# A change to a kernel

A Trainium2 kernel in raw Bass. Each change is traced through the code before it is run; then its result is given, and at the end why.

## The inputs

From the reference program:

~~~python
D_MODEL = 1024
BATCH = 1
SEQ = 2048
DEPTH = 1
DEC_BATCH = 8
DEC_SEQ = 16
PAST_LEN = 128
CHUNK = 64
D_MIX = D_MODEL
D_A = D_MIX // 2
D_B = D_MIX - D_A
N_GROUPS_A = 4
GROUP_DIM_A = D_A // N_GROUPS_A
GMLP_CHUNK = 128
N_HEADS_B = 8
HEAD_DIM_B = D_B // N_HEADS_B
LEFT_CHUNKS = 8
BAND = (LEFT_CHUNKS + 1) * CHUNK
MAX_REL = 128
N_REL = 2 * MAX_REL + 1
D_IN = 3 * D_A + 4 * D_B
ALPHA = (2 * DEPTH) ** 0.25
BETA = (8 * DEPTH) ** -0.25
LN_EPS = 1e-5
kernel_name = "hybrid_gmlp_bandattn_stream_step"
_drawn_inputs = setup_inputs
def setup_inputs(seed: int = 0) -> dict:
    key = jax.random.key(seed)
    ks = jax.random.split(key, 13)
    kv_past = min(LEFT_CHUNKS * CHUNK, PAST_LEN)
    def nrm(k, shape):
        return jax.random.normal(k, shape, jnp.float32)
    return {
        'x_prompt': nrm(ks[0], (BATCH, SEQ, D_MODEL)),
        'x_sample': nrm(ks[1], (DEC_BATCH, DEC_SEQ, D_MODEL)),
        'cache_k': nrm(ks[2], (DEPTH, DEC_BATCH, kv_past, N_HEADS_B, HEAD_DIM_B)),
        'cache_v': nrm(ks[3], (DEPTH, DEC_BATCH, kv_past, N_HEADS_B, HEAD_DIM_B)),
        'w_in': nrm(ks[4], (DEPTH, D_MODEL, D_IN)) * (D_MODEL ** -0.5),
        'w_sgu': nrm(ks[5], (DEPTH, N_GROUPS_A, GMLP_CHUNK, GMLP_CHUNK)) * (GMLP_CHUNK ** -0.5),
        'b_sgu': 1.0 + 0.1 * nrm(ks[6], (DEPTH, N_GROUPS_A, GMLP_CHUNK)),
        'ln_v_g': 1.0 + 0.1 * nrm(ks[7], (DEPTH, D_A)),
        'ln_v_b': 0.02 * nrm(ks[8], (DEPTH, D_A)),
        'rel_bias': 0.2 * nrm(ks[9], (DEPTH, N_HEADS_B, N_REL)),
        'w_out': nrm(ks[10], (DEPTH, D_MIX, D_MODEL)) * (D_MIX ** -0.5 * BETA),
        'ln_g': 1.0 + 0.1 * nrm(ks[11], (DEPTH, D_MODEL)),
        'ln_b': 0.02 * nrm(ks[12], (DEPTH, D_MODEL)),
    }
def setup_inputs(seed=0):
    import zlib
    import numpy as np
    out = dict(_drawn_inputs(seed))
    spreads = {}
    factors = {'b_sgu': 4.051, 'ln_v_b': 2.957, 'rel_bias': 8.0, 'ln_b': 2.906}
    for name, (base, spread) in spreads.items():
        noise = np.random.default_rng([zlib.crc32(name.encode()), seed]).standard_normal(out[name].shape)
        drawn = base * np.exp(spread * noise) if base else spread * noise
        out[name] = __import__('jax').numpy.asarray(drawn.astype(out[name].dtype))
    for name, factor in factors.items():
        out[name] = (out[name] * factor).astype(out[name].dtype)
    return out
~~~

## The kernel

This version passes the check below. Parts that the changes do not touch are left out, as marked.

~~~python
import numpy as np
import concourse.bass as bass
from concourse import mybir
from contextlib import ExitStack
P = 128
D = 1024
KC = D // P
HK = KC // 2
SEQ = 2048
SB, SN = 8, 16
T = SEQ + SB * SN
TILES = T // P
PTILES = SEQ // P
GRP = 4
HD = 64
HEADS = 8
PAST = 128
SKEYS = PAST + SN
WIN = 640
CLIP = 128
REL = 6 * P
KEEP = 512
NEAR = 320
ALPHA = 2.0 ** 0.25
EPS = 1e-5
QSCALE = -(HD ** -0.5)
MASKED = 3.0e38
KR = 6
TAIL = 4
IDLE_PRODUCTS = 8
HALF_S = SB * SN // 2
ORDER = np.concatenate([np.arange(0, 1536), np.arange(SEQ, SEQ + HALF_S), np.arange(1536, SEQ),
                        np.arange(SEQ + HALF_S, T)])
PASSES = 2
WIDTH = [512, 576]
SPLIT = [1, 2]
BLOCK_AT = [(0, 512), (1024, 1600)]
BLOCK_TILE = [(0, 4), (8, 12)]
PAIRS = [("u", 0), ("za", 0), ("u", 2), ("za", 2), ("k", 0), ("k", 2), ("q", 0), ("q", 2), ("z", 0), ("z", 2)]
NP = len(PAIRS)
OPS = 7
ALL_PAIRS = PASSES * NP
SUM_OF = [0, 2, 0, 1, 0, 3, 2]
FINAL = [(0, 0), (1, 1), (1, 0), (0, 1)]
COPY_OF = [0, 2, 2, 1]
KO = [0, 1, 2, 3, 4, 5, 7, 6]
V_MID = 8
V_EARLY = 13
LAG = 4
def tile_seq(kind, t):
    return t if kind == "va" else TILES + 1 + t
def events():
    out = [("va", t) for t in range(TILES)]
    out += [("f", m, p) for m in range(NP) for p in range(OPS)]
    out += [("v", t) for t in range(V_MID)]
    out += [("f", m, p) for m in range(NP, ALL_PAIRS) for p in range(OPS)]
    return out + [("v", t) for t in range(V_MID, TILES)]
EVENTS = events()
DONE = {event: n + 1 for n, event in enumerate(EVENTS)}
def pair_of(m):
    return m // NP, PAIRS[m % NP][0], PAIRS[m % NP][1]
def unit_of(n):
    pas, kind, g0 = pair_of(n // 4)
    dg, tb = FINAL[n % 4]
    return pas, kind, g0 + dg, tb
NUNITS = 4 * ALL_PAIRS
def counted(kinds):
    out = {}
    for n in range(NUNITS):
        if unit_of(n)[1] in kinds:
            out[n] = len(out) + 1
    return out
U_COUNT = counted(("u",))
ZA_COUNT = counted(("za",))
HANDED = counted(("z", "za", "q", "k"))
U_UNITS = list(U_COUNT)
def stores():
    place, count, turn = {}, [0] * 4, 0
    def staged(event, slots, each):
        place[event] = [(s, count[s]) for s in slots]
        for s in slots:
            count[s] += each
# ... lines 83 to 98 left out
STAGED, STORES = stores()
def k_tail_stores():
    out, count = {}, [0, 0]
    for n in range(NUNITS):
        pas, kind, _, tb = unit_of(n)
        if pas and kind == "k":
            count[n % 2] += 1 + tb
            out[n] = count[n % 2]
    return out, count
KT_AFTER, KT_ALL = k_tail_stores()
def step_builds(step):
    m, p = divmod(step, OPS)
    pas = m // NP
    first, last = pas * NP * OPS, (pas + 1) * NP * OPS
    out = []
    if step - first in FIRST_IN:
        out += [("op", pas * NP, FIRST_IN[step - first])]
    b, p_b = divmod(step - LAG, OPS)
    if step - LAG >= first and b + 1 < (pas + 1) * NP:
        out.append(("op", b + 1, p_b))
    return out + [("piece", pas + 1, j) for j in PIECES_IN.get(last - step, ())]
FIRST_IN = {0: 3, 1: 6}
FIRST_EARLY = [0, 1, 2, 4, 5]
PIECES_IN = {4: (0,), 3: (1,), 2: (2,), 1: (3, 4)}
PIECES_AFTER = [5, 7, 6]
def builds():
    out = [("piece", 0, j) for j in KO]
    for pas in range(PASSES):
        out += [("op", pas * NP, p) for p in FIRST_EARLY]
        for step in range(pas * NP * OPS, (pas + 1) * NP * OPS):
            out += step_builds(step)
        out += [("piece", pas + 1, j) for j in PIECES_AFTER]
    return {what: n + 1 for n, what in enumerate(out)}
BUILT = builds()
X_FIRST = [(kc, p) for kc in range(HK) for p in range(4)]
X_REST = [(kc, p) for p in range(4, OPS) for kc in range(HK)]
X_IN_TILE = [{}, {}]
# ... lines 136 to 138 left out
X_IN_STEP = {step: X_REST[3 * step:3 * step + 3] for step in range(4)}
def x_pieces(pas, kc, p):
    return pas * HK * OPS + (X_FIRST + X_REST).index((kc, p)) + 1
XT_ORDER = [("va", 0, 0), ("va", 1, 0), ("va", 0, 1), ("va", 1, 1)]
XT_ORDER += [("va", t, h) for t in range(2, TILES) for h in range(2)]
XT_ORDER += [("v", t, h) for t in range(TILES) for h in range(2)]
XT_COUNT = {half: n + 1 for n, half in enumerate(XT_ORDER)}
XT_PLACES = 7
def xt_place(kind, t, h):
    if kind == "v" and h == 0 and t in (1, V_MID + 1):
        return 6
    if tile_seq(kind, t) % 2:
        return 2 + h
    return 4 + h if kind == "v" and t > V_MID else h
TOKEN_TILES = [e for e in EVENTS if e[0] in ("va", "v")]
def xt_loads_before(kind, t, h):
    seq = tile_seq(kind, t)
    return sum(tile_seq(*e) % 2 == seq % 2 and tile_seq(*e) < seq for e in TOKEN_TILES)
def xt_user_before(kind, t, h):
    had = [e for e in TOKEN_TILES if xt_place(*e, h) == xt_place(kind, t, h) and tile_seq(*e) < tile_seq(kind, t)]
    return had[-1] if had else None
def tile_number(kind, t):
    return t + 1 + (TILES if kind == "v" else 0)
def key_tiles(t):
    return min(t, 4) + 1
UNITS = [(t, p) for t in range(PTILES) for p in range(GRP)]
NU = len(UNITS)
def turned_copies(u):
    return 3 if key_tiles(UNITS[u][0]) > 4 else 1
def before(count):
    out = [0]
    for u in range(NU):
        out.append(out[-1] + count(u))
    return out
COPIES_BEFORE = before(turned_copies)
TURNED_BEFORE = before(lambda u: 4 if key_tiles(UNITS[u][0]) > 4 else 2)
V_CYCLES = TILES - V_EARLY
CYCLES = V_CYCLES + 2 * TILES
START = [V_CYCLES + 2 * n for n in range(TILES)]
STORE = [START[n] + (3 if n < TILES - TAIL else 2) for n in range(TILES)]
X_LOAD = [V_CYCLES, V_CYCLES] + [STORE[n - 2] for n in range(2, TILES)]
POOL_TILES = TILES - TAIL
SLOTS = 4
WO_IN = {V_CYCLES - 2: [(), (0,)], V_CYCLES - 1: [(1,), (2, 3)], V_CYCLES: [(4, 5), (6, 7)]}
STREAM_IN = [V_CYCLES + 3 + 2 * b for b in range(SB)]
def at_cycle(cycle, later):
    return [b for b in range(SB) if STREAM_IN[b] + later == cycle]
def key_runs(t):
    if t == 2:
        return [(0, 1, 0), (0, 3, P)]
    if t < 4:
        return [(0, t + 1, 0)]
    first = (t - 4) % KR
    n = 2 if KR - first in (1, 2) else 3
    return [(first, n, 512 - n * P), ((first + n) % KR, 5 - n, 512)]
def score_columns(t):
    return (key_runs(t)[0][2], 512 if t == 2 else key_tiles(t) * P)
def skewed(s_skew, heads, queries, past, keys):
    first = WIN - 1 - past
    flat = s_skew.rearrange("h i m -> h (i m)")[heads, first:first + queries * REL]
    return flat.rearrange("h (i m) -> i h m", m=REL)[:, :, 0:keys]
def hybrid_stream_step(nc, x, x_t, x_tiles, w_tok, w_pair, w_o, w_sgu, b_sgu, ln_v_g, ln_v_b, ln_v_cols, rel_rev, ln_g, ln_b,
                       cache_k, cache_v, y_out, v_all, k_tail, gv_out):
    f32, f32r = mybir.dt.float32, mybir.dt.float32r
    ALU = mybir.AluOpType
    ACT = mybir.ActivationFunctionType
    ctx = ExitStack()
    with ctx:
        def dram(name, shape, dt=f32):
            return nc.dram_tensor(name, shape, dt).ap()
        def sem(name):
            return ctx.enter_context(nc.semaphore(name))
# ... lines 211 to 218 left out
        def at(name, offset, shape, dt=f32):
            return nc.alloc_sbuf_tensor_at(name, [P, *shape], dt, offset=base + offset)
# ... lines 221 to 229 left out
        copy_at = 8 * HK * WIDTH[1] * OPS
        copies = [at(f"copy{j}", copy_at + 4 * WIDTH[1] * i, [WIDTH[1]]) for j, i in enumerate((1, 0, 2))]
        s1 = at("s1", copy_at + 8192, [HK, P])
        ring_at = copy_at + 10240
# ... lines 234 to 264 left out
        slab = ctx.enter_context(nc.sbuf_tensor("slab", [P, (here + base - nc.sbuf_base) // 4], f32))
# ... lines 266 to 297 left out
        s_ps = [ctx.enter_context(nc.psum_tensor(f"s_ps{h}", [P, 1024], f32)) for h in range(2)]
        pt_both = ctx.enter_context(nc.psum_tensor("pt_ps", [P, 2, 8, HD], f32))
        oo_ps = ctx.enter_context(nc.psum_tensor("oo_ps", [P, 1024], f32))
# ... lines 301 to 338 left out
        proj_done = sem("proj_done")
        tile_evac = sem("tile_evac")
        copied = sem("copied")
        added = sem("added")
        handed = sem("handed")
        u_gelu = sem("u_gelu")
# ... lines 345 to 413 left out
        FINISHED = counted(("z", "q", "k"))
        LAST_F = DONE["f", ALL_PAIRS - 1, OPS - 1]
        def sum_at(p, pas):
            held = sums[SUM_OF[p]]
            return held[:, 0, 0:WIDTH[0]] if SPLIT[pas] == 1 else held[:, :, 0:WIDTH[pas] // 2]
        def wide(held, pas):
            held = held[:, 0:WIDTH[pas]]
            return held if SPLIT[pas] == 1 else held.rearrange("p (c j) -> p c j", c=2)
        def unit_sum(n):
            pas, kind, _, tb = unit_of(n)
            return u[FINAL[n % 4][0]][tb] if kind == "u" else cs[n % 2]
        def key_slots(rows, i, first, count):
            if first + count <= KR:
                return k[rows, first:first + count, i, :]
            held = k[rows, first, i, :]
            return bass.AP(held.tensor, held.offset, [held.ap[0], [(1 - KR) * 2 * GRP * P, 2], [1, P]])
        def slot(unit, h):
            return (2 * unit + h) % SLOTS
        def out_bank(half):
            return s_ps[0][:, 0:512] if V_CYCLES + half > NU // 2 and half % 2 else out_ps[:]
        def out_free(half):
            return half - 1 if V_CYCLES + half > NU // 2 else half
        def has_fifth(unit):
            return 0 <= unit < NU and key_tiles(UNITS[unit][0]) > 4
        def closes_tile(unit):
            return 0 <= unit < NU and UNITS[unit][1] == GRP - 1
        block = ctx.enter_context(nc.Block())
        @block.sync
        def _(sp):
            def load_xt(kind, t, h):
                had = xt_user_before(kind, t, h)
                if had:
                    if h:
                        sp.wait_ge(proj_done, DONE[had])
                    else:
                        sp.wait_ge(xt_freed, tile_number(*had))
                sp.dma_start(xt_f[xt_place(kind, t, h)][:],
                             x_tiles[t, :, HK * h:HK * h + HK, :]).then_inc(xt_loaded[tile_seq(kind, t) % 2][h], 16)
            def load_xo(a, kc):
                for p, at_k, tb in ((0, kc, 0), (4, kc, 1), (6, HK + kc, 1), (3, HK + kc, 0)):
                    t0 = BLOCK_AT[a][tb]
                    sp.dma_start(xo_f[a][p][:, kc, :], x_t[:, at_k, t0:t0 + WIDTH[a]]).then_inc(xo_loaded[a][kc], 16)
            def store_mix(t):
                sp.wait_ge(mix_copied, t + 1)
                s = STAGED["va", t][0][0]
                held = st[s][:, 0:512].rearrange("p (g t) -> p g t", g=GRP)
                if t < PTILES:
                    t0 = t * P + (HALF_S if t >= 12 else 0)
                    sp.dma_start(s_mix[:, :, t0:t0 + P].rearrange("g c t -> c g t"), held).then_inc(st_stored[s], 16)
                else:
                    for tb in range(2):
                        t0 = BLOCK_AT[1][tb] + KEEP
                        sp.dma_start(s_mix[:, :, t0:t0 + HALF_S].rearrange("g c t -> c g t"),
                                     held[:, :, tb * HALF_S:(tb + 1) * HALF_S]).then_inc(st_stored[s], 16)
            def load_mixb(j):
                pas, _, g, tb = unit_of(U_UNITS[j])
                t0 = BLOCK_AT[pas][tb]
                sp.dma_start(mixb[j % 2][:, 0:WIDTH[pas]], s_mix[g, :, t0:t0 + WIDTH[pas]]).then_inc(mixb_loaded[j % 2], 16)
# ... lines 472 to 495 left out
            def mixb_after(n):
                if n in U_COUNT:
                    j = U_COUNT[n] - 1
                    if j + 2 < len(U_UNITS) and j + 2 not in (8, 9):
                        sp.wait_ge(u_mixed, j + 1)
                        load_mixb(j + 2)
            def store_v(t):
                s = STAGED["v", t][0][0]
                sp.wait_ge(tile_evac, tile_number("v", t))
                sp.dma_start(v_all[t * P:t * P + P, :], st[s][:, 0:512]).then_inc(st_stored[s], 16)
            def load_qk(t):
                sp.dma_start(q[t % 2][:].bitcast(f32), s_q[t].rearrange("c a g j -> c (a g) j")).then_inc(qk_loaded[t % 2], 16)
                sp.dma_start(k[:, t % KR].bitcast(f32), s_k[t].rearrange("c a g j -> c (a g) j")).then_inc(qk_loaded[t % 2], 16)
            def load_v(t):
                s, before = STAGED["v", t][0]
                sp.wait_ge(st_stored[s], 16 * (before + 1))
                sp.dma_start(v[t % KR][:], v_all[t * P:t * P + P, :]).then_inc(v_loaded[t % 2], 16)
            def load_z(t):
                sp.dma_start(z[t % 2][:], s_z[t]).then_inc(z_loaded[t % 2], 16)
            def load_y(n):
                if n >= 2:
                    sp.wait_ge(out_done, 2 * n - 2)
                sp.dma_start(yr[n % 2][:, 0:GRP, :], s_y[n]).then_inc(y_loaded[n % 2], 16)
            def load_x(n):
                if n >= 2:
                    sp.wait_ge(r_stored[n % 2], 16 * (n // 2))
                sp.dma_start(r[n % 2][:], x[n * P:n * P + P, :]).then_inc(r_loaded[n % 2], 16)
            def load_wo(j):
                h, k0 = j // 4, 2 * (j % 4)
                sp.dma_start(wo_raw[h][:, k0:k0 + 2, :], w_o[h, :, k0:k0 + 2, :]).then_inc(wo_loaded[j], 16)
            def load_keys(b):
                sp.dma_start(kt[:, :, 0:PAST], cache_k[b, :, :, :]).then_inc(k_loaded, 16)
            def load_values(b):
                sp.dma_start(vc[:], cache_v[b, :, :]).then_inc(vs_loaded, 16)
                sp.dma_start(vnew[0:SN, :], v_all[SEQ + b * SN:SEQ + b * SN + SN, :]).then_inc(vs_loaded, 16)
# ... lines 531 to 567 left out
            for pas in range(PASSES):
                for m in range(NP * pas, NP * pas + NP):
                    for p in range(OPS):
# ... lines 571 to 585 left out
                        if m == NP * pas + NP - 1 and p == 0:
# ... lines 587 to 591 left out
                            load_xt("v", t + 1, 0)
                sp.wait_ge(added, 4 * NP * (pas + 1) - 1)
                load_xt("v", V_MID * pas + 1, 1)
                store_unit(4 * NP * (pas + 1) - 1)
                if pas == 0:
                    sp.wait_ge(added, 4 * NP)
                    for t in range(V_MID):
                        if t < HK:
# ... lines 600 to 716 left out
        def _(pool):
# ... lines 718 to 729 left out
            def sum_x(a, j):
                kc, i = divmod(j, 4)
                out, first, second = ((1, 4, 0), (2, 6, 1), (4, 6, 4), (5, 3, 2))[i]
                done = 16 * a + j
                if i == 0:
                    pool.wait_ge(xo_loaded[a][kc], 64)
                if done:
                    pool.wait_ge(x_summed, done)
                nc.gpsimd.tensor_tensor(xo_f[a][out][:, kc, :], xo_f[a][first][:, kc, :], xo_f[a][second][:, kc, :],
                                        ALU.subtract).then_inc(x_summed, 1)
# ... lines 740 to 760 left out
            def gate_u(n):
                if n not in U_COUNT:
                    return
                pas, _, _, tb = unit_of(n)
                j = U_COUNT[n] - 1
                held = unit_sum(n)[:, 0:WIDTH[pas]]
                pool.wait_ge(mix_scaled, j + 1)
                pool.wait_ge(u_gelu, j + 1)
                nc.gpsimd.tensor_tensor(held, held, mixb[j % 2][:, 0:WIDTH[pas]], ALU.mult).then_inc(u_mixed, 1)
# ... lines 770 to 829 left out
        def _(act):
            def load_piece(stage, j):
                act.dma_start(wp_raw[:, j, 1, :], w_tok[min(stage, 1), :, j, :]).then_inc(piece_loaded[j], 16)
            def load_block(m, j):
                act.dma_start(blocks[j][:], w_pair[m % NP, j, :, :, :]).then_inc(block_loaded[j], 16)
            def w_high_part(what):
                if what[0] == "piece":
                    _, stage, j = what
                    act.wait_ge(piece_loaded[j], 16 * (stage + 1))
                    nc.scalar.activation(wp[:, j, 0, :], wp_raw[:, j, 1, :], ACT.Copy).then_inc(w_high, 1)
                    return
                _, m, p = what
# ... lines 842 to 847 left out
                if p in (0, 3, 5):
                    act.wait_ge(block_loaded[{0: 0, 3: 1, 5: 3}[p]], 16 * (m + 1))
                else:
                    act.wait_ge(w_summed, 4 * m + {1: 1, 2: 2, 4: 3, 6: 4}[p])
                nc.scalar.activation(wf[:, p, 0], operand[p][:], ACT.Copy).then_inc(w_high, 1)
            def xt_high_part(kind, t, h):
                b = xt_place(kind, t, h)
                act.wait_ge(xt_loaded[tile_seq(kind, t) % 2][h], 16 * (xt_loads_before(kind, t, h) + 1))
                nc.scalar.activation(xt_h[b][:], xt_f[b][:], ACT.Copy).then_inc(xt_high, 1)
            def xo_high_part(a, kc, p):
                if p in (0, 3, 6):
                    act.wait_ge(xo_loaded[a][kc], 64)
                else:
                    act.wait_ge(x_summed, 16 * a + 4 * kc + {1: 1, 2: 2, 4: 3, 5: 4}[p])
                nc.scalar.activation(xo_h[a][p][:, kc, :], xo_f[a][p][:, kc, :], ACT.Copy).then_inc(xo_high, 1)
            def copy_mix(t):
                s, stored = STAGED["va", t][0]
                act.wait_ge(mix_done, t + 1)
                if stored:
                    act.wait_ge(st_stored[s], 16 * stored)
                nc.scalar.activation(st[s][:, 0:512], mix_ps[t % 2], ACT.Copy).then_inc(mix_copied, 1)
            def normalise_va(t):
                act.wait_ge(shift_v_ready, t + 1)
                nc.scalar.activation(st[t % 2][:, 0:512], st[t % 2][:, 0:512], ACT.Identity, bias=shift_v[:],
                                     scale=rstd_v[:]).then_inc(vn_ready, 1)
            def copy_sum(m, p):
                if p not in (0, 2, 4):
                    return
                act.wait_ge(proj_done, DONE["f", m, p])
                if m and p < 4:
                    act.wait_ge(added, 4 * m - 3 if p == 0 else 4 * m)
                pas = m // NP
                nc.scalar.activation(wide(copies[p // 2], pas), sum_at(p, pas), ACT.Copy).then_inc(copied, 1)
            def hand(n):
                pas, kind, g, tb = unit_of(n)
                held = unit_sum(n)[:, 0:WIDTH[pas]]
                act.wait_ge(added, n + 1)
                if kind == "u":
                    nc.scalar.activation(held, held, ACT.Gelu).then_inc(u_gelu, 1)
                    return
                s, stored = STAGED["unit", n][0]
                if stored:
                    act.wait_ge(st_stored[s], 16 * stored)
                out = st[s][:, 0:WIDTH[pas]]
                if kind in ("z", "za"):
                    nc.scalar.activation(out, held, ACT.Tanh, scale=0.5).then_inc(handed, 1)
                    return
                scale = QSCALE if kind == "q" else 1.0
                if pas:
                    nc.scalar.activation((qs if kind == "q" else ks)[:, g, tb * HALF_S:(tb + 1) * HALF_S],
                                         held[:, KEEP:WIDTH[1]], ACT.Copy, scale=scale)
                nc.scalar.activation(out.bitcast(f32r), held, ACT.Copy, scale=scale).then_inc(handed, 1)
            def copy_v(t):
                s, stored = STAGED["v", t][0]
                act.wait_ge(proj_done, DONE["v", t])
                act.wait_ge(st_stored[s], 16 * stored)
                nc.scalar.activation(st[s][:, 0:512], tile_ps[2 * (t % 2)], ACT.Copy).then_inc(tile_evac, 1)
            for j in KO[:2]:
                load_piece(0, j)
            act.wait_ge(const_ready, 2)
            nc.scalar.activation(spare[:], eps[:], ACT.Copy)
            for j in KO[2:]:
                load_piece(0, j)
# ... lines 911 to 941 left out
            for pas in range(PASSES):
                first, last = NP * pas * OPS, NP * (pas + 1) * OPS
                for step in range(first, last):
# ... lines 945 to 957 left out
                    if step == first + 2:
                        act.wait_ge(w_ready, BUILT["op", m, 0])
                        act.wait_ge(w_summed, 4 * m + 3)
                        load_block(m + 1, 0)
                    if p == 5 and m + 2 < ALL_PAIRS and m + 1 < NP * (pas + 1):
                        act.wait_ge(w_ready, BUILT["op", m + 1, 0])
                        act.wait_ge(w_summed, 4 * (m + 1) + 3)
                        load_block(m + 2, 0)
                    if p in (1, 2, 3) and m + 1 < (NP * (pas + 1) if p == 1 else ALL_PAIRS):
                        act.wait_ge(w_ready, BUILT["op", m, {1: 3, 2: 4, 3: 5}[p]])
                        if p == 1:
# ... lines 969 to 1006 left out
            def copy_turned(unit):
# ... lines 1008 to 1010 left out
                if n > 4:
                    act.wait_ge(turned, TURNED_BEFORE[unit] + 2)
                    for half in range(2):
                        held = pt[unit % 2][:, 8:10, HD * half:HD * half + HD]
                        nc.scalar.activation(held, fifth_ps[half].rearrange("p (g t) -> p g t", g=2), ACT.Copy).then_inc(pt_copied, 1)
                act.wait_ge(turned, TURNED_BEFORE[unit + 1])
                if unit == 1:
                    act.wait_ge(ya_full, len(ZA_COUNT))
                m = min(8, 2 * n)
                held = pt[unit % 2][:, 0:m, :].rearrange("p g (h t) -> p h g t", h=2)
                nc.scalar.activation(held, pt_both[:, :, 0:m, :], ACT.Copy).then_inc(pt_copied, 1)
            def exponent(unit, h):
                if not 0 <= unit < NU:
                    return
                n = score_columns(UNITS[unit][0])[1]
                s = slot(unit, h)
                act.wait_ge(biased, 2 * unit + h + 1)
                nc.scalar.activation(prob[s][:, 0:n], prob[s][:, 0:n], ACT.Exp, bias=low[:, s:s + 1], scale=-1.0,
                                     accum_out=den[:, s:s + 1]).then_inc(expd, 1)
            def stream_exponent(b):
                act.wait_ge(s_biased, b + 1)
                nc.scalar.activation(prob_s[:], prob_s[:], ACT.Exp, bias=low[:, SLOTS:SLOTS + 1], scale=-1.0,
                                     accum_out=den[:, SLOTS:SLOTS + 1]).then_inc(s_expd, 1)
            def place_stream(b):
                at_b = slice(b * SN, b * SN + SN)
                if b == 0:
                    act.wait_ge(qd_zero, 1)
                else:
                    act.wait_ge(s_scored, b)
                nc.scalar.activation(kt[:, :, PAST:SKEYS], ks[:, :, at_b], ACT.Copy).then_inc(q_ready, 1)
                nc.scalar.activation(qd[0:HD, :, 0:SN], qs[0:HD, :, at_b], ACT.Copy).then_inc(q_ready, 1)
                nc.scalar.activation(qd[HD:P, :, SN:2 * SN], qs[HD:P, :, at_b], ACT.Copy).then_inc(q_ready, 1)
            def copy_stream(b):
                if b == 0:
                    act.wait_ge(st_stored[0], 16 * STORES[0])
                else:
                    act.wait_ge(s_weighed, b)
                act.wait_ge(s_turned, 2 * (b + 1))
                nc.scalar.activation(pts[:, 0, :], s_ps[0][:, 0:P], ACT.Copy).then_inc(s_copied, 1)
                nc.scalar.activation(pts[0:SN, 1, :], s_ps[0][0:SN, P:2 * P], ACT.Copy).then_inc(s_copied, 1)
            def keep_sums(b):
                if b:
                    act.wait_ge(so_back, b)
                act.wait_ge(s_weighed, b + 1)
                nc.scalar.activation(so[:], o_ps[:, 0:P], ACT.Copy).then_inc(so_kept, 1)
            def y_high_part(n):
                act.wait_ge(y_loaded[n % 2], 16 * (n // 2 + 1))
                if n < PTILES:
                    act.wait_ge(gated, n + 1)
                    nc.scalar.activation(yh[n % 2][:], yr[n % 2][:], ACT.Copy).then_inc(y_high, 1)
                else:
                    act.wait_ge(ys_ready, 2 * SB)
                    nc.scalar.activation(yh[n % 2][:, GRP:KC, :], ysb[:], ACT.Copy)
                    nc.scalar.activation(yh[n % 2][:, 0:GRP, :], yr[n % 2][:, 0:GRP, :], ACT.Copy).then_inc(y_high, 1)
            def centre(n):
                act.wait_ge(shifted, n + 1)
                nc.scalar.activation(r[n % 2][:], r[n % 2][:], ACT.Identity, bias=shift[n % 2][:],
                                     scale=rstd[n % 2][:]).then_inc(centred, 1)
            def high_wo(j):
                h, k0 = j // 4, 2 * (j % 4)
                held = (slice(None), slice(k0, k0 + 2), slice(None))
                act.wait_ge(wo_loaded[j], 16)
                nc.scalar.activation(wo_h[h][held], wo_raw[h][held], ACT.Copy).then_inc(wo_high, 1)
            for cycle in range(CYCLES):
                copy_turned(2 * cycle - 2)
# ... lines 1076 to 1114 left out
        def _(dve):
            def w_low_part(what):
                dve.wait_ge(w_high, BUILT[what])
                if what[0] == "piece":
                    j = what[2]
                    nc.vector.tensor_tensor(wp[:, j, 1, :], wp_raw[:, j, 1, :], wp[:, j, 0, :].bitcast(f32),
                                            ALU.subtract).then_inc(w_ready, 1)
                else:
                    p = what[2]
                    nc.vector.tensor_tensor(wf[:, p, 1], operand[p][:], wf[:, p, 0].bitcast(f32),
                                            ALU.subtract).then_inc(w_ready, 1)
            def xt_low_part(kind, t, h):
                b = xt_place(kind, t, h)
                dve.wait_ge(xt_high, XT_COUNT[kind, t, h])
                nc.vector.tensor_tensor(xt_l[b][:], xt_f[b][:], xt_h[b][:].bitcast(f32),
                                        ALU.subtract).then_inc(xt_ready, 1)
            def xo_low_part(a, kc, p):
                dve.wait_ge(xo_high, x_pieces(a, kc, p))
                dve.wait_ge(x_summed, 16 * a + 4 * kc + 4)
                nc.vector.tensor_tensor(xo_l[a][p][:, kc, :], xo_f[a][p][:, kc, :], xo_h[a][p][:, kc, :].bitcast(f32),
                                        ALU.subtract).then_inc(xo_ready, 1)
            def add_sums(m, p):
                if p < 3:
                    return
                n, pas = 4 * m + p - 3, m // NP
                if n == 4:
                    dve.wait_ge(rel_stored, 32)
                if n == 5:
                    dve.wait_ge(gv_stored, 16)
                if n - 2 in KT_AFTER:
                    dve.wait_ge(kf_stored[n % 2], 16 * KT_AFTER[n - 2])
                dve.wait_ge(proj_done, DONE["f", m, p])
                dve.wait_ge(copied, 3 * m + (1 if p == 3 else 3))
                nc.vector.tensor_tensor(wide(unit_sum(n), pas), sum_at(p, pas) if p != 4 else sum_at(1, pas),
                                        wide(copies[COPY_OF[p - 3]], pas), ALU.add).then_inc(added, 1)
            def finish_unit(n):
                pas, kind, _, tb = unit_of(n)
                if kind == "u":
                    return
                src = unit_sum(n)[:, 0:WIDTH[pas]]
                held = st[STAGED["unit", n][0][0]][:, 0:WIDTH[pas]]
                dve.wait_ge(handed, HANDED[n])
                if kind == "z":
                    nc.vector.scalar_tensor_tensor(out=held, in0=held, scalar=1.0, in1=src, op0=ALU.add,
                                                   op1=ALU.mult).then_inc(finished, 1)
                if kind == "za":
                    nc.vector.scalar_tensor_tensor(out=held, in0=held, scalar=1.0, in1=src, op0=ALU.add,
                                                   op1=ALU.mult).then_inc(za_scaled, 1)
                    dve.wait_ge(za_scaled, ZA_COUNT[n])
                    dve.wait_ge(u_mixed, ZA_COUNT[n])
                    nc.vector.scalar_tensor_tensor(out=held, in0=held, scalar=0.5,
                                                   in1=u[FINAL[n % 4][0]][tb][:, 0:WIDTH[pas]],
                                                   op0=ALU.mult, op1=ALU.mult).then_inc(ya_full, 1)
                if kind in "qk":
                    s_low, stored = STAGED["unit", n][1]
                    if stored:
                        dve.wait_ge(st_stored[s_low], 16 * stored)
                    nc.vector.scalar_tensor_tensor(out=st[s_low][:, 0:WIDTH[pas]].bitcast(f32r), in0=src,
                                                   scalar=QSCALE if kind == "q" else 1.0, in1=held,
                                                   op0=ALU.mult, op1=ALU.subtract).then_inc(finished, 1)
            nc.vector.memset(st[3][:, 0:P], 1.0).then_inc(warm_ready, 1)
            w_low_part(("piece", 0, KO[0]))
# ... lines 1177 to 1301 left out
            def add_stream_bias(b):
                if b == 0:
                    dve.wait_ge(sbias_loaded, 16 * HEADS)
                    dve.wait_ge(st_stored[0], 16 * STORES[0])
                else:
                    dve.wait_ge(s_turned, 2 * b)
                dve.wait_ge(s_scored, b + 1)
                dve.nop(nofuse=True)
                nc.vector.tensor_tensor_reduce(out=prob_s[:], in0=s_ps[0][:, 0:SKEYS], in1=sbias[:], scale=1.0,
                                               scalar=MASKED, op0=ALU.add, op1=ALU.min,
                                               accum_out=low[:, SLOTS:SLOTS + 1]).then_inc(s_biased, 1)
            def normalise(unit, h):
                if not 0 <= unit < NU:
                    return
                t, _ = UNITS[unit]
                lo, n = P if t == 2 else 0, score_columns(t)[1]
                s, count = slot(unit, h), 2 * unit + h + 1
                dve.wait_ge(expd, count)
                nc.vector.reciprocal(rden[:, s:s + 1], den[:, s:s + 1]).then_inc(rden_ready, 1)
                dve.wait_ge(rden_ready, count)
                nc.vector.tensor_scalar(prob[s][:, lo:n], prob[s][:, lo:n], rden[:, s:s + 1], None,
                                        ALU.mult).then_inc(normed, 1)
            def normalise_stream(b):
                dve.wait_ge(s_expd, b + 1)
                nc.vector.reciprocal(rden[:, SLOTS:SLOTS + 1], den[:, SLOTS:SLOTS + 1]).then_inc(s_rden_ready, 1)
                dve.wait_ge(s_rden_ready, b + 1)
                nc.vector.tensor_scalar(prob_s[:], prob_s[:], rden[:, SLOTS:SLOTS + 1], None, ALU.mult).then_inc(s_normed, 1)
            def gate(t):
                dve.wait_ge(z_loaded[t % 2], 16 * (t // 2 + 1))
                if t >= 2:
                    dve.wait_ge(out_done, 2 * t - 2)
                dve.wait_ge(weighed, GRP * (t + 1))
                nc.vector.scalar_tensor_tensor(out=yr[t % 2][:, GRP:KC, :],
                                               in0=o_ps[:].rearrange("p (g t) -> p g t", g=GRP), scalar=0.5,
                                               in1=z[t % 2][:], op0=ALU.mult, op1=ALU.mult).then_inc(gated, 1)
            def gate_stream(b):
                at_b = slice(b * SN, b * SN + SN)
                dve.wait_ge(zs_loaded, 16)
                if b == 0:
                    dve.wait_ge(st_stored[2], 16 * STORES[2])
                dve.wait_ge(so_back, b + 1)
                o = s_ps[1][:, P:2 * P].rearrange("p (g t) -> p g t", g=GRP)
                for h in range(2):
                    rows = slice(HD * h, HD * h + HD)
                    nc.vector.scalar_tensor_tensor(out=ysb[rows, :, at_b], in0=o[rows, :, SN * h:SN * h + SN],
                                                   scalar=0.5, in1=zs[rows, :, at_b], op0=ALU.mult,
                                                   op1=ALU.mult).then_inc(ys_ready, 1)
            def residual(n, h):
                at_h = slice(512 * h, 512 * h + 512)
                if h == 0:
                    dve.wait_ge(r_loaded[n % 2], 16 * (n // 2 + 1))
                dve.wait_ge(out_done, 2 * n + h + 1)
                nc.vector.scalar_tensor_tensor(out=r[n % 2][:, at_h], in0=r[n % 2][:, at_h], scalar=ALPHA,
                                               in1=out_bank(2 * n + h), op0=ALU.mult, op1=ALU.add).then_inc(out_read, 1)
            def statistics(n, h):
                at_h = slice(512 * h, 512 * h + 512)
                dve.wait_ge(out_read, 2 * n + h + 1)
                nc.vector.bn_stats(stats_o[:, 6 * h:6 * h + 6], r[n % 2][:, at_h]).then_inc(half_stats, 1)
            def moments(n):
                if n >= 2:
                    dve.wait_ge(rstd_ready, n - 1)
                    dve.wait_ge(centred, min(n - 1, POOL_TILES))
                dve.wait_ge(half_stats, 2 * n + 2)
                dve.nop(nofuse=True)
                nc.vector.bn_aggr(mv[n % 2][:], stats_o[:]).then_inc(mv_ready, 1)
# ... lines 1367 to 1379 left out
            def biases(unit):
                if unit < NU:
                    for h in range(2):
                        add_bias(unit, h)
            def low_wo(j):
                h, k0 = j // 4, 2 * (j % 4)
                held = (slice(None), slice(k0, k0 + 2), slice(None))
                dve.wait_ge(wo_high, j + 1)
                nc.vector.tensor_tensor(wo_l[h][held], wo_raw[h][held], wo_h[h][held].bitcast(f32),
                                        ALU.subtract).then_inc(wo_done, 1)
            def y_low_part(n):
                dve.wait_ge(y_high, n + 1)
                if n < PTILES:
                    nc.vector.tensor_tensor(yl[n % 2][:], yr[n % 2][:], yh[n % 2][:].bitcast(f32),
                                            ALU.subtract).then_inc(y_split, 1)
                else:
                    nc.vector.tensor_tensor(yl[n % 2][:, GRP:KC, :], ysb[:], yh[n % 2][:, GRP:KC, :].bitcast(f32), ALU.subtract)
                    nc.vector.tensor_tensor(yl[n % 2][:, 0:GRP, :], yr[n % 2][:, 0:GRP, :],
                                            yh[n % 2][:, 0:GRP, :].bitcast(f32), ALU.subtract).then_inc(y_split, 1)
# ... lines 1399 to 1417 left out
                if n >= 0:
                    residual(n, h)
                for b in at_cycle(cycle, 0):
                    add_stream_bias(b)
                biases(2 * cycle + 1)
                if n >= 0:
                    statistics(n, h)
                    if h == 1:
                        moments(n)
                        if n >= POOL_TILES:
                            finish(n)
                if 1 <= cycle < V_CYCLES - 1:
                    for h in range(2):
                        xt_low_part("v", V_EARLY + cycle + 1, h)
                if cycle in WO_IN:
                    for j in WO_IN[cycle][1]:
                        low_wo(j)
        @block.tensor
        def _(pe):
            def project_tile(kind, t, h0, h1):
                out = tile_ps[t % 4 if kind == "va" else 2 * (t % 2)]
                first, last = (kind, t) in (("v", 0), ("v", V_MID)), (kind, t) in (("va", TILES - 1), ("v", V_MID - 1))
                if h0 == 0:
                    if kind == "v":
                        pe.wait_ge(tile_evac, tile_number(kind, t) - 2)
                    elif t >= 4:
                        pe.wait_ge(tile_evac, t - 3)
                    if (kind, t) == ("v", V_MID):
                        pe.wait_ge(copied, 3 * ALL_PAIRS)
                    if (kind, t) == ("v", V_MID + 1):
                        pe.wait_ge(added, 4 * ALL_PAIRS - 3)
                for h in range(h0, h1):
                    pe.wait_ge(xt_ready, XT_COUNT[kind, t, h])
                    b = xt_place(kind, t, h)
                    for i in range(HK):
                        kc = KO[HK * h + i]
                        if first:
                            pe.wait_ge(w_ready, BUILT["piece", 1 if t == 0 else 2, kc])
                        for a, (xx, side) in enumerate(((xt_h, 0), (xt_h, 1), (xt_l, 0))):
                            made = nc.tensor.matmul(out, xx[b][:, kc % HK, :], wp[:, kc, side, :],
                                                    start=(h, i, a) == (0, 0, 0), stop=(h, i, a) == (1, HK - 1, 2))
                            if (h, i, a) == (1, 0, 0):
                                made.then_inc(xt_freed, 1)
                        if last and (h, i) != (1, HK - 1):
                            made.then_inc(w_freed, 1)
                if h1 == 2:
                    made.then_inc(proj_done, 1)
            def mix(t):
                if t == 0:
                    pe.wait_ge(const_ready, 6)
                    for row, held in zip(row_ps, (wt, wts)):
                        nc.tensor.matmul(row[:], st[3][:, 0:P], held[:].rearrange("p g t -> p (g t)"),
                                         start=True, stop=True).then_inc(row_sums, 1)
                pe.wait_ge(vn_ready, t + 1)
                if t == 1:
                    pe.wait_ge(mix_b_ready, GRP)
                if t >= 2:
                    pe.wait_ge(mix_copied, t - 1)
                for g in range(GRP):
                    made = nc.tensor.matmul(mix_ps[t % 2][:, g * P:(g + 1) * P], st[t % 2][:, g * P:(g + 1) * P],
                                            (wt if t < PTILES else wts)[:, g, :], start=True, stop=True)
                made.then_inc(mix_done, 1)
            def product(m, p):
                pas = m // NP
                if m % NP == 0:
                    pe.wait_ge(xo_ready, x_pieces(pas, HK - 1, p))
                    if p == 0 and pas:
                        pe.wait_ge(tile_evac, tile_number("v", V_MID - 2))
                    if p == 1 and not pas:
                        pe.wait_ge(tile_evac, TILES - 1)
                    if p == 3:
                        pe.wait_ge(tile_evac, tile_number("v", V_MID - 1) if pas else TILES)
                    if p == 1:
                        pe.wait_ge(mix_b_ready, 2 * GRP)
                    if p == 5:
                        pe.wait_ge(mix_copied, TILES)
                pe.wait_ge(w_ready, BUILT["op", m, p])
                if p == 0 and m:
                    pe.wait_ge(copied, 3 * m)
                if p == 1 and m:
                    pe.wait_ge(added, 4 * m)
                if p in (2, 4):
                    pe.wait_ge(copied, 3 * m + p // 2)
                if p == 6:
                    pe.wait_ge(added, 4 * m + 2)
                n = WIDTH[pas] // SPLIT[pas]
                for c in range(SPLIT[pas]):
                    out = sums[SUM_OF[p]][:, c, 0:n]
                    for kc in range(HK):
                        for a, (side, xx) in enumerate(((0, xo_h), (0, xo_l), (1, xo_h))):
                            made = nc.tensor.matmul(out, wf[:, p, side, kc, :], xx[pas][p][:, kc, c * n:(c + 1) * n],
                                                    start=kc == 0 and a == 0 and p in (0, 1, 3, 5),
                                                    stop=kc == HK - 1 and a == 2, skip_group_check=True)
                made.then_inc(proj_done, 1)
            pe.wait_ge(warm_ready, 1)
            for _ in range(IDLE_PRODUCTS):
                nc.tensor.matmul(out_ps[:, 0:P], st[3][:, 0:P], st[3][:, 0:P], start=True, stop=True)
            for i, kc in enumerate(KO):
                h, j = i // HK, kc % HK
                pe.wait_ge(w_high, BUILT["piece", 0, kc])
                for t in range(2):
                    if i % HK == 0:
                        pe.wait_ge(xt_high, XT_COUNT["va", t, h])
                    made = nc.tensor.matmul(tile_ps[t], xt_h[xt_place("va", t, h)][:, j, :], wp[:, kc, 0, :], start=i == 0, stop=False)
                    if i == HK:
                        made.then_inc(xt_freed, 1)
                pe.wait_ge(w_ready, BUILT["piece", 0, kc])
                for t in range(2):
                    nc.tensor.matmul(tile_ps[t], xt_h[xt_place("va", t, h)][:, j, :], wp[:, kc, 1, :], start=False, stop=False)
                if i % HK == 0:
                    pe.wait_ge(xt_ready, XT_COUNT["va", 1, h])
                for t in range(2):
                    made = nc.tensor.matmul(tile_ps[t], xt_l[xt_place("va", t, h)][:, j, :], wp[:, kc, 0, :], start=False, stop=i == KC - 1)
                    if i == KC - 1:
                        made.then_inc(proj_done, 1)
            for t in range(2, TILES):
                project_tile("va", t, 0, 1)
                mix(t - 2)
                project_tile("va", t, 1, 2)
            for pas in range(PASSES):
                for m in range(NP * pas, NP * pas + NP):
                    for p in range(OPS):
                        product(m, p)
                        if (m, p) == (0, 0):
                            mix(TILES - 2)
                        if (m, p) == (0, 2):
                            mix(TILES - 1)
                if pas == 0:
                    for t in range(V_MID):
                        project_tile("v", t, 0, 2)
            for t in range(V_MID, V_EARLY):
                project_tile("v", t, 0, 2)
            def scores(unit):
                if unit >= NU:
                    return
                t, p = UNITS[unit]
                if p == 0:
                    pe.wait_ge(qk_loaded[t % 2], 32 * (t // 2 + 1))
                if unit == 0:
                    pe.wait_ge(copied, 3 * ALL_PAIRS)
                    pe.wait_ge(added, NUNITS)
                if (t, p) == (4, 0):
                    pe.wait_ge(tile_evac, 2 * TILES)
                if unit > 0:
                    pe.wait_ge(biased, 2 * unit)
                if unit % 2:
                    for b in at_cycle(unit // 2, 0):
                        pe.wait_ge(s_biased, b + 1)
                    for b in at_cycle(unit // 2, 1):
                        pe.wait_ge(s_copied, 2 * (b + 1))
                    for b in at_cycle(unit // 2, 3):
                        pe.wait_ge(ys_ready, 2 * (b + 1))
                runs = key_runs(t)
                for first, count, at_c in runs:
                    if at_c == 512 and has_fifth(unit - 2):
                        pe.wait_ge(pt_copied, COPIES_BEFORE[unit - 2] + 2)
                    for i, (a, c) in enumerate(((0, 0), (0, 1), (1, 0))):
                        for h in range(2):
                            rows = slice(HD * h, HD * h + HD)
                            last = nc.tensor.matmul(s_ps[h][:, at_c:at_c + count * P], q[t % 2][rows, a * GRP + p, :],
                                                    key_slots(rows, c * GRP + p, first, count),
                                                    start=i == 0, stop=i == 2)
                            if i == 2 and first == runs[-1][0] and at_c == runs[-1][2]:
                                last.then_inc(scored, 1)
            def stream_scores(b, cycle):
                pe.wait_ge(k_loaded, 16 * (b + 1))
                pe.wait_ge(q_ready, 3 * (b + 1))
                pe.wait_ge(biased, 4 * cycle + 2)
                for p in range(GRP):
                    last = nc.tensor.matmul(s_ps[0][2 * SN * p:2 * SN * (p + 1), 0:SKEYS], qd[:, p, :], kt[:, p, :],
                                            start=True, stop=True)
                last.then_inc(s_scored, 1)
            def turn(unit):
# ... lines 1591 to 1606 left out
                if unit == 0:
                    pe.wait_ge(added, NUNITS)
                else:
                    pe.wait_ge(pt_copied, COPIES_BEFORE[unit])
# ... lines 1611 to 1619 left out
            def turn_stream(b, cycle):
                pe.wait_ge(s_normed, b + 1)
                pe.wait_ge(biased, 4 * cycle + 2)
                nc.tensor.transpose(s_ps[0][:, 0:P], prob_s[:, 0:PAST], ident[:]).then_inc(s_turned, 1)
                nc.tensor.transpose(s_ps[0][0:SN, P:2 * P], prob_s[:, PAST:SKEYS], ident[:]).then_inc(s_turned, 1)
            def weigh(unit):
# ... lines 1626 to 1629 left out
                if p == 0:
                    if t:
                        pe.wait_ge(gated, t)
                    else:
                        pe.wait_ge(added, NUNITS)
                    streams = len([b for b in range(SB) if STREAM_IN[b] + 2 <= 2 * t + 1])
                    if streams:
# ... lines 1637 to 1646 left out
            def weigh_stream(b, cycle):
                pe.wait_ge(s_copied, 2 * (b + 1))
                pe.wait_ge(gated, (cycle - 1) // 2)
                pe.wait_ge(vs_loaded, 32 * (b + 1))
                for src, vals in ((pts[:, 0, :], vc), (pts[0:SN, 1, :], vnew)):
                    n = PAST if vals is vc else SN
                    for g in range(GRP):
                        cols = slice(2 * SN * g, 2 * SN * (g + 1))
                        last = nc.tensor.matmul(o_ps[cols, 0:P], src[:, cols], vals[0:n, g * P:(g + 1) * P],
                                                start=vals is vc, stop=vals is vnew, skip_group_check=True,
                                                tile_position=(0, 2 * SN * g))
                last.then_inc(s_weighed, 1)
            def turn_back(b, cycle):
                pe.wait_ge(so_kept, b + 1)
                pe.wait_ge(biased, 4 * cycle + 2)
                nc.tensor.transpose(s_ps[1][:, P:2 * P], so[:], ident[:]).then_inc(so_back, 1)
            def project_out(n, h, c0, c1):
# ... lines 1664 to 1668 left out
                if c0 == 0:
                    if half:
                        pe.wait_ge(out_read, out_free(half))
                    else:
                        pe.wait_ge(added, NUNITS)
                for c in range(c0, c1):
                    for a, (y, w) in enumerate(((yh, wo_h), (yh, wo_l), (yl, wo_h))):
# ... lines 1676 to 1679 left out
            def middle(cycle):
                if cycle < V_CYCLES:
                    project_tile("v", V_EARLY + cycle, 0, 2 if cycle == V_CYCLES - 1 else 1)
                    return
                n, h = divmod(cycle - V_CYCLES, 2)
                project_out(n, h, 0, 4)
                for b in at_cycle(cycle, 3):
                    turn_back(b, cycle)
                project_out(n, h, 4, 8)
# ... lines 1689 to 1726 left out
def kernel(x_prompt, x_sample, cache_k, cache_v, w_in, w_sgu, b_sgu, ln_v_g, ln_v_b, rel_bias, w_out, ln_g, ln_b):
# ... lines 1728 to 1732 left out
    args = {n: nc.dram_tensor(n, a.shape, mybir.dt.from_np(a.dtype), kind="ExternalInput").ap()
            for n, a in arrays.items()}
    outs = {"y_out": (T, D), "v_all": (T, HEADS * HD), "k_tail": (GRP, P, T - SEQ + KEEP), "gv_out": (SB * SN, 512)}
    for n, shape in outs.items():
        args[n] = nc.dram_tensor(n, shape, mybir.dt.float32, kind="ExternalOutput").ap()
# ... lines 1738 to 1747 left out
~~~

## The check

Each version is built for the chip and then run in the instruction-level simulator with its race detector on. The run must end, and the outputs must be finite and agree with the reference within bounds. A version can fail by a data race, a semaphore race, a deadlock, NaN or inf, wrong values, a read of memory that it has not written, or a refusal by the build. The simulator fills memory that was never written with NaN and refuses most reads of bytes that still belong to an earlier tile.

## Change 1, to the kernel above

~~~diff
--- before.py
+++ after.py
@@ -42,7 +42,7 @@
 ALL_PAIRS = PASSES * NP
 SUM_OF = [0, 2, 0, 1, 0, 3, 2]
 FINAL = [(0, 0), (1, 1), (1, 0), (0, 1)]
-COPY_OF = [0, 2, 2, 1]
+COPY_OF = [0, 0, 2, 1]
 KO = [0, 1, 2, 3, 4, 5, 7, 6]
 V_MID = 8
 V_EARLY = 13
@@ -873,10 +873,13 @@
             def copy_sum(m, p):
                 if p not in (0, 2, 4):
                     return
+                pas = m // NP
+                if p == 4:
+                    act.wait_ge(added, 4 * m + 1)
+                    nc.scalar.activation(wide(copies[0], pas), sum_at(1, pas), ACT.Copy).then_inc(copied, 1)
                 act.wait_ge(proj_done, DONE["f", m, p])
                 if m and p < 4:
-                    act.wait_ge(added, 4 * m - 3 if p == 0 else 4 * m)
-                pas = m // NP
+                    act.wait_ge(added, 4 * m - 2 if p == 0 else 4 * m)
                 nc.scalar.activation(wide(copies[p // 2], pas), sum_at(p, pas), ACT.Copy).then_inc(copied, 1)
             def hand(n):
                 pas, kind, g, tb = unit_of(n)
@@ -1144,8 +1147,8 @@
                 if n - 2 in KT_AFTER:
                     dve.wait_ge(kf_stored[n % 2], 16 * KT_AFTER[n - 2])
                 dve.wait_ge(proj_done, DONE["f", m, p])
-                dve.wait_ge(copied, 3 * m + (1 if p == 3 else 3))
-                nc.vector.tensor_tensor(wide(unit_sum(n), pas), sum_at(p, pas) if p != 4 else sum_at(1, pas),
+                dve.wait_ge(copied, 4 * m + (1, 3, 4, 4)[p - 3])
+                nc.vector.tensor_tensor(wide(unit_sum(n), pas), sum_at(p, pas),
                                         wide(copies[COPY_OF[p - 3]], pas), ALU.add).then_inc(added, 1)
             def finish_unit(n):
                 pas, kind, _, tb = unit_of(n)
@@ -1443,7 +1446,7 @@
                     elif t >= 4:
                         pe.wait_ge(tile_evac, t - 3)
                     if (kind, t) == ("v", V_MID):
-                        pe.wait_ge(copied, 3 * ALL_PAIRS)
+                        pe.wait_ge(copied, 4 * ALL_PAIRS)
                     if (kind, t) == ("v", V_MID + 1):
                         pe.wait_ge(added, 4 * ALL_PAIRS - 3)
                 for h in range(h0, h1):
@@ -1493,13 +1496,14 @@
                         pe.wait_ge(mix_copied, TILES)
                 pe.wait_ge(w_ready, BUILT["op", m, p])
                 if p == 0 and m:
-                    pe.wait_ge(copied, 3 * m)
+                    pe.wait_ge(copied, 4 * m)
+                    pe.wait_ge(added, 4 * m - 2)
                 if p == 1 and m:
                     pe.wait_ge(added, 4 * m)
                 if p in (2, 4):
-                    pe.wait_ge(copied, 3 * m + p // 2)
+                    pe.wait_ge(copied, 4 * m + p // 2)
                 if p == 6:
-                    pe.wait_ge(added, 4 * m + 2)
+                    pe.wait_ge(copied, 4 * m + 3)
                 n = WIDTH[pas] // SPLIT[pas]
                 for c in range(SPLIT[pas]):
                     out = sums[SUM_OF[p]][:, c, 0:n]
@@ -1554,7 +1558,7 @@
                 if p == 0:
                     pe.wait_ge(qk_loaded[t % 2], 32 * (t // 2 + 1))
                 if unit == 0:
-                    pe.wait_ge(copied, 3 * ALL_PAIRS)
+                    pe.wait_ge(copied, 4 * ALL_PAIRS)
                     pe.wait_ge(added, NUNITS)
                 if (t, p) == (4, 0):
                     pe.wait_ge(tile_evac, 2 * TILES)
~~~

### Trace

1. The hunks in order.
- `COPY_OF` `[0, 2, 2, 1]` to `[0, 0, 2, 1]`: the add at p=4 takes `copies[0]`.
- `copy_sum`: at p=4 an added ACT copy of `sum_at(1, pas)` (`sums[2]`) into `copies[0]`, after `added >= 4m+1`. The wait at p=0 goes from `4m-3` to `4m-2`.
- `add_sums`: `copied` thresholds become `4m + (1, 3, 4, 4)`. The PSUM operand at p=4 becomes `sum_at(4)` (`sums[0]`).
- `project_tile` at `V_MID`: `copied` goes from `3*ALL_PAIRS` to `4*ALL_PAIRS`.
- `product`: `copied` thresholds use 4m. p=0 also waits `added >= 4m-2`. p=6 waits `copied >= 4m+3` in place of `added >= 4m+2`.
- `scores`: `copied` goes to `4*ALL_PAIRS`.

2. Arithmetic first. `SUM_OF = [0, 2, 0, 1, 0, 3, 2]`, so p=0,2,4 accumulate in `sums[0]` and p=1,6 in `sums[2]`, while p=3 uses `sums[1]` and p=5 uses `sums[3]`. Old add at p=4: `sums[2]` after p=1 plus `copies[2]`, which is `sums[0]` after p=4. New: `sums[0]` after p=4 plus `copies[0]`, which is `sums[2]` after p=1. The same two terms are added. The other three adds keep their operands, and `copies[0]` at p=3 still holds p=0's value. Values agree.

3. Counts of `copied` in one pair: p=0 gives 4m+1, p=2 gives 4m+2, the new copy 4m+3, the p=4 copy 4m+4. For m=0 these are 1, 2, 3, 4; for m=10, 41 to 44; for m=19, 77 to 80. `4*ALL_PAIRS` = 80 agrees. PE's p=2 waits 4m+1 and p=4 waits 4m+2, each the copy of `sums[0]` before the next accumulation. All three match.

4. Can the new copy overwrite `copies[0]` early? Its other reader is the p=3 add, n=4m, whose completion makes `added` 4m+1. `act.wait_ge(added, 4 * m + 1)` closes it. Its source `sums[2]` was written by p=1. ACT has already waited for `DONE["f", m, 2]` in the p=2 copy, and matmuls complete in order. The next writer, p=6, waits `copied >= 4m+3`. Closed both ways.

5. Can the next pair overwrite `copies`? `copy_sum(m+1, 0)` waits `added >= 4(m+1)-2 = 4m+2`, the p=4 add. For m+1=1 that is 2, for m+1=19 it is 74. `copies[1]` waits `added >= 4(m+1)`, the p=6 add. `copies[2]` at p=4 follows that same wait on ACT. The DVE adds at p=5 and p=6 wait 4m+4, covering `copies[2]` and `copies[1]`. These close.

6. Can the new wait form a cycle? ACT at (m,4) waits for the DVE add of (m,3), which needs p=3's product and `copied >= 4m+1` from ACT's (m,0). The DVE add of (m,4) needs 4m+3, then PE's next p=0 needs `added` 4m+2. Each arrow points backward in step order. The calls to `copy_sum` and `add_sums` sit in left-out lines, so their interleaving with `w_high_part` and `hand` cannot be checked. The printed dependencies show no cycle.

7. Who reads `sums[0]` after p=4 now? ACT: `act.wait_ge(proj_done, DONE["f", m, p])`, then `wide(copies[2], pas)` from `sum_at(4, pas)`. DVE: `dve.wait_ge(proj_done, DONE["f", m, p])` and `copied >= 4m+3`, then `sum_at(4, pas)`. The value 4m+3 is the increment of the copy before ACT's read of `sums[0]`; that read gives 4m+4. ACT's read waits only for `proj_done`. Nothing orders the two reads.

8. Do they really meet? Take m=0. The p=3 add and the new copy of 512 columns each take well under the p=4 product, which is 12 matmuls of 512 columns. At 0.833 ns per element the ACT copy is about 0.6 µs; 12 matmuls of N=512 at about 216 ns take about 2.6 µs. If both queues are free, ACT and DVE are both parked on `DONE["f", 0, 4]` and start together, on the same columns of the same bank in all 128 partitions. In pass 1 both also walk two chunks in the same order. This is a systematic overlap, subject only to queued work.

9. Is a read against a read harmless? The Trainium skill's PSUM page says it is not: any two different engines on one bank and quadrant collide, ScalarE read with VectorE read included, with a hardware error and mostly wrong data. The old code met no such case here: DVE read `sums[1]`, `sums[2]`, `sums[3]`, and ACT only `sums[0]`, and the p=4 add waited for `3m+3`. So this is a PSUM bank conflict under the chip's rule. Whether the simulator's detector counts two readers is not visible.

10. Next writer of `sums[0]`: p=0 of m+1 waits `copied >= 4(m+1)` and `added >= 4(m+1)-2`, both readers. Closed inside the pass and at m=10.

11. What follows the last pair, m=19? `project_tile("v", 8)` writes `tile_ps[0]`. The allocation is left out. The old wait for tile 8 was for all copies alone, which were the readers of `sums[0]`, and tile 9 in `tile_ps[2]` waits `added >= 77`, the reader of `sums[1]`. Also p=0 of pass 1 waits for the evacuation of tile 6, a `tile_ps[0]` tile. This points to `tile_ps[0]` sharing memory with `sums[0]`, probably its second bank, since tile 0 after pass 0 needs no such wait.

12. Does tile 8 wait for the new DVE reader of `sums[0]`? That add is n=77, `added` 78. PE waits `copied >= 80`, which only says ACT's copy finished. The dropped `added >= 4m+2` at p=6 was exactly 78 for m=19, and nothing printed replaces it. `w_ready` for `("piece", 2, 0)` belongs to step `last-4`, that is p=3, so it need not follow the p=4 add. `xt_ready` for tile 8 may order it, but where DVE makes that half is left out. In time, p=5 and p=6 lie between, so actual overlap is unlikely; as an ordering it is open.

13. The new operands are legal: ACT reads PSUM and writes SBUF fp32, and DVE has one PSUM input and one SBUF input. `scores` waits `copied >= 80` and `added >= 80`. Closed.

14. Weighing: values, `copies` reuse and counts hold. Two faults remain, both of the same class. The first and more regular is the unordered ACT and DVE read of `sums[0]` from pair 0 on, a bank conflict. The second is the possible unordered write of tile 8 after the m=19 add, dependent on left-out lines. The forecast is a race report on PSUM; a pass remains possible if the detector ignores paired reads and the hidden order covers tile 8.

Verdict before the run: it fails with a data race (chance of passing: 40 in 100).

### Result

The version failed with a data race.

~~~text
PsumBankConflict: PSUM bank conflict (core 0): DVE READ(s_ps0) and the earlier Activation READ(s_ps0) both use PSUM bank 0, partitions 0-31, and nothing orders them: the earlier instruction is Activation instruction #151 and engine DVE is only synchronized with Activation instructions through #150.
Prior Instruction I-2046 : ACT Activation wait:S[proj_done]>=22 out=[dt.float32@copy2_98_set:[[576, 128], [1, 512]]] in=[dt.float32@s_ps0_set:[[1024, 128], [1, 512]], 0, 1, 0] func=ActivationFunctionType.Copy  update:S[copied]++1
Current Instruction I-4315 : DVE TensorTensor wait:S[copied]>=3 out=[dt.float32@u1_1_112_set:[[576, 128], [1, 512]]] in=[dt.float32@s_ps0_set:[[1024, 128], [1, 512]], dt.float32@copy0_96_set:[[576, 128], [1, 512]]] op=AluOpType.add  update:S[added]++1
~~~

## Trying a fix

Step 7 found it: for m=0, DVE's `copied>=3` covers only the new copy, while I-2046, parked on `proj_done>=22`, reads `s_ps0` too. The p=4 add needs `4m+4`. Step 12's tile 8, likely sharing `sums[0]`, needs `added >= 78` as well.

~~~diff
--- before.py
+++ after.py
@@ -1148,5 +1148,5 @@
                     dve.wait_ge(kf_stored[n % 2], 16 * KT_AFTER[n - 2])
                 dve.wait_ge(proj_done, DONE["f", m, p])
-                dve.wait_ge(copied, 4 * m + (1, 3, 4, 4)[p - 3])
+                dve.wait_ge(copied, 4 * m + (1 if p == 3 else 4))
                 nc.vector.tensor_tensor(wide(unit_sum(n), pas), sum_at(p, pas),
                                         wide(copies[COPY_OF[p - 3]], pas), ALU.add).then_inc(added, 1)
@@ -1448,4 +1448,5 @@
                     if (kind, t) == ("v", V_MID):
                         pe.wait_ge(copied, 4 * ALL_PAIRS)
+                        pe.wait_ge(added, 4 * ALL_PAIRS - 2)
                     if (kind, t) == ("v", V_MID + 1):
                         pe.wait_ge(added, 4 * ALL_PAIRS - 3)
~~~

At `4m+4` the DVE read of `sums[0]` follows both ACT copies, and the next ACT and PE accesses already wait `added >= 4m+2`. Tile 8 gains the missing DVE reader at 78. ACT has no wait on DVE between its two p=4 copies except `added >= 4m+1`, so no new cycle shows. The risk left is a hidden line that leaned on PE's former p=6 wait, or hidden queue order; a pass is likelier than not. Chance of passing: 84 in 100.

The patched version passed the check.

The run confirms that with DVE waiting for `4m+4` the bank conflict is gone and no deadlock follows; the patched version was not run on a chip. The patch cures the fault, giving up the overlap of two reads that must not meet. The tile 8 wait guesses at the left-out `tile_ps` allocation, and no run tested it alone. The forecast's "between its two p=4 copies" is false: `added >= 4m+1` stands before both.

## Why change 1 failed

Two engines may not use one PSUM bank and quadrant unordered, even to read. The rule comes from the message and from the Trainium skill's PSUM page, which measured ScalarE read against VectorE read as a hardware error with mostly wrong data. Before the change the p=4 add waited for the p=4 copy's own increment. A chip would be harmed whenever the reads overlap, which is likely here since both wait on the same product (not run).

The trace in hindsight. Step 7 decided it, and step 9 supplied the rule for two readers. The result settles step 9's open doubt: the detector does count paired reads.

Steps 11 and 12 rested on left-out lines and on an inference about where `tile_ps[0]` lies. Their second fault, tile 8 against the m=19 add of `sums[0]`, was not reached by the failing run. The patched version waits `added >= 78` there, so whether tile 8 needed it stays open.

Step 6 left the hidden call order open; the patched version ran to its end with its two stronger waits.

To carry over. When a change makes an engine read a PSUM bank and quadrant that another engine also reads, check that the two reads are ordered, whichever comes first: the later one must wait for an increment raised by the earlier read itself, or by something ordered after that read. The increment of the instruction before the earlier read is not enough. Waiting for the matmul that wrote the bank orders neither reader against the other.
